# A change to a kernel

A Trainium2 kernel in raw Bass. Each change is traced through the code before it is run; then its result is given, and at the end why.

## The inputs

From the reference program:

~~~python
D_MODEL = 1024
BATCH = 1
SEQ = 256
DEPTH = 2
HEAD_DIM = 64
NA_HEADS = 8
DIFF_HEADS = 4
GQA_Q_HEADS = 8
GQA_KV_HEADS = 2
BRANCH_WIDTH = 512
N_BRANCHES = 3
D_FF = 2816
GRID_W = 64
NA_WIN_ROWS = 8
NA_WIN_COLS = 16
WINDOW = 128
BLOCK = 128
T5_BUCKETS = 32
T5_MAX_DIST = 128
T5_HEADS = DIFF_HEADS + GQA_Q_HEADS
NEG_INF = -1e30
EPS = 1e-6
PROJ_SPLITS = (
    NA_HEADS * HEAD_DIM, NA_HEADS * HEAD_DIM, NA_HEADS * HEAD_DIM,
    DIFF_HEADS * 2 * HEAD_DIM, DIFF_HEADS * 2 * HEAD_DIM, DIFF_HEADS * 2 * HEAD_DIM,
    GQA_Q_HEADS * HEAD_DIM, GQA_KV_HEADS * HEAD_DIM, GQA_KV_HEADS * HEAD_DIM,
)
W_IN_COLS = sum(PROJ_SPLITS)
PROJ_OFFSETS = tuple(sum(PROJ_SPLITS[:i + 1]) for i in range(len(PROJ_SPLITS) - 1))
CHUNK = 64
N_MEM = 256
N_A_LAYERS = DEPTH // 2
N_B_LAYERS = DEPTH - N_A_LAYERS
MAIN_WIDTH = 3 * D_MODEL // 4
MEM_WIDTH = D_MODEL // 4
MIX_WIDTH = MAIN_WIDTH + MEM_WIDTH
HG_HEAD_DIM = 128
HG_HEADS = MAIN_WIDTH // HG_HEAD_DIM
MEM_HEADS = 4
def setup_inputs(seed=0):
    out = dict(first_inputs(seed))
    for name, value in second_inputs(seed + 1).items():
        if name != "x":
            out[name + "_2"] = value
    return out
def setup_inputs(seed=0):
    import zlib
    import numpy as np
    out = dict(_drawn_inputs(seed))
    spreads = {}
    factors = {'b_gate': 8.0,
     'na_rpb': 3.627,
     'diff_subln_g': 3.693,
     'gqa_sink': 8.0,
     'ffn1_norm_2': 4.724,
     'mix_norm_2': 3.891,
     'mem_norm_2': 8.0,
     'mem_q_gain_2': 8.0,
     'mem_k_gain_2': 8.0,
     'hgrn_o_gain_2': 5.566,
     'fox_q_gain_2': 25.037,
     'kv_norm_2': 8.0,
     'fox_f_bias_2': 5.952,
     'fox_k_gain_2': 21.96,
     'ffn2_norm_2': 5.561}
    for name, (base, spread) in spreads.items():
        noise = np.random.default_rng([zlib.crc32(name.encode()), seed]).standard_normal(out[name].shape)
        drawn = base * np.exp(spread * noise) if base else spread * noise
        out[name] = __import__('jax').numpy.asarray(drawn.astype(out[name].dtype))
    for name, factor in factors.items():
        out[name] = (out[name] * factor).astype(out[name].dtype)
    return out
~~~

## The kernel

This version passes the check below. Parts that the changes do not touch are left out, as marked.

~~~python
import math
from contextlib import ExitStack
import numpy as np
import concourse.bass as bass
from concourse import mybir
F32 = mybir.dt.float32
F32R = mybir.dt.float32r
ALU = mybir.AluOpType
ACT = mybir.ActivationFunctionType
AX_X = mybir.AxisListType.X
P = 128
D_MODEL = 1024
SEQ = 256
# ... lines 14 to 17 left out
TT = SEQ // P
HD = 64
EPS = 1e-6
SCALE = HD ** -0.5
# ... lines 22 to 25 left out
AHEAD = 2
FFN_SLOTS = FT + FT // 2
C_ID, C_BLK, C_PRE, C_ONE, C_NAM, C_SEG, C_LEFT, C_HM, C_CAUS, C_HOT, C_GM, C_END = np.cumsum(
    [0, P, P, P, P, GRID_W, 7 * P, P, 7 * HD, TT * SEQ, 512, 512]).tolist()
R_NORM, R_FINAL, R_FFN1, R_MIX, R_MEM, R_KV, R_FFN2 = 0, 48, 56, 72, 88, 104, 112
R_BG, R_LB, R_HG, R_SUB, R_MQ, R_MK, R_FQ, R_FK, R_FB, R_BOTH, R_EPS = 0, 48, 54, 55, 57, 59, 61, 62, 63, 64, 72
def constants():
# ... lines 33 to 45 left out
    c[:, C_HM + 6 * HD:C_HM + 7 * HD] = np.tile(np.eye(HD), (2, 1))
# ... lines 47 to 76 left out
        self.fill = [0] * 8
        self.o = 0
        self.link = 0
    def use(self, bank):
        self.fill[bank] += 1
        return self.fill[bank]
# ... lines 83 to 91 left out
def mixed_transformer(nc, A, C, out):
# ... lines 93 to 115 left out
    MIX_STEPS = [6, 8, 9, 11, 12, 13, 15, 16, 18, 19, 21, 22, 24, 25, 26]
    V_SLOTS = {4: 0, 5: 2, 10: 4, 11: 6, 14: 8}
    MEM_UNITS = [("mem", j, j * P) for j in range(2)]
    FOX_UNITS = [("mem", j) for j in range(2)] + [("fox", j) for j in range(6)]
# ... lines 120 to 151 left out
    with ExitStack() as ctx:
# ... lines 153 to 162 left out
        sq = sb("sq", [P, KT, SEQ])
# ... lines 164 to 169 left out
        epsc = sb("epsc", [P, 1])
        memk = sb("memk", [P, DEPTH, 2, SEQ])
        memv = sb("memv", [P, DEPTH, TT, 2 * P])
        negm = sb("negm", [P, 2, 2, TT])
        ssum = sb("ssum", [P, 2, 2, TT])
# ... lines 175 to 181 left out
        qn = sb("qn", [P, 2, SEQ])
# ... lines 183 to 192 left out
        K = 1024
# ... lines 194 to 240 left out
        Lf = at("Lf", 30 * K, [P, 2, 2, TT, SEQ])
# ... lines 242 to 246 left out
        fln = at("fln", 44 * K, [P, TT, P])
# ... lines 248 to 250 left out
        ps = ctx.enter_context(nc.psum_tensor("ps", [P, 8, 512], F32))
# ... lines 252 to 269 left out
        filled = [sem(f"filled{i}") for i in range(8)]
        drained = [sem(f"drained{i}") for i in range(8)]
        l_ready, p_exp, p_ready = sem("l_ready"), sem("p_exp"), sem("p_ready")
        y_hi, y_lo = sem("y_hi"), sem("y_lo")
        qn_sq, qn_rs, qn_done = sem("qn_sq"), sem("qn_rs"), sem("qn_done")
# ... lines 275 to 372 left out
        def _(pool):
            n = Place()
            nc.gpsimd.memset(rows[:, :, :], 0.0).then_inc(zeroed, 1)
            nc.gpsimd.memset(epsc[:, :], EPS).then_inc(zeroed, 1)
# ... lines 377 to 384 left out
            pool.dma_start(lamp[:, :, :, :], bass.AP(lam.tensor, 0, [[0, P], [4 * HD, DEPTH], [HD, 4], [1, HD]])).then_inc(vec_in, 16)
# ... lines 386 to 396 left out
            for kind, *arg in PLAN:
                if kind == "mix":
                    l = arg[0]
                    s = 24 * l
                    for u, (what, j, _) in enumerate(MIX_UNITS):
                        for c in range(1 if what == "diff" else 2):
                            r = n_bias % 4
                            if n_bias >= 4:
                                pool.wait_ge(l_ready, freed[n_bias - 4])
# ... lines 406 to 433 left out
        def _(pe):
# ... lines 435 to 502 left out
            def slot(g, gr, e, er, rhs, nts=(0, 1), hooks=None, waits=None):
# ... lines 504 to 541 left out
            def qk_norm(src=qn, b=7):
                n.q += 1
                pe.wait_ge(qn_sq, n.q)
                fill(b)
                mm(ps[:, b, :], blk, src[:, :, :].rearrange("p a n -> p (a n)"), start=True, stop=True).then_inc(filled[b], 1)
            def unit_steps(units, L, PT, queries, keys, values, ready):
                turned = {}
                u0 = n.u
# ... lines 550 to 575 left out
                def turn(u, c):
                    if 0 <= u < len(units) and not (c and units[u][0] == "diff"):
                        if c == 0:
                            pe.wait_ge(p_ready, u0 + u + 1)
# ... lines 580 to 588 left out
            for kind, *arg in PLAN:
# ... lines 590 to 637 left out
                elif kind == "ffn":
# ... lines 639 to 656 left out
                    def gate_totals():
# ... lines 658 to 662 left out
                        mm(ps[:, 5, 12:24], pre, fln[:, 1, f12], start=False, stop=True).then_inc(filled[5], 1)
# ... lines 664 to 728 left out
                elif kind == "mix":
# ... lines 730 to 736 left out
                    for s in range(27):
                        step = MIX_STEPS.index(s) if s in MIX_STEPS else None
# ... lines 739 to 837 left out
                elif kind == "hgrn":
                    e0 = n.e
                    def head(what, hh, t):
                        if what == "turn":
                            pe.wait_ge(summed, e0 + 3 * (hh // 2) + 3)
                            pe.wait_ge(lf_done, hh // 2 + 1)
# ... lines 844 to 858 left out
                        elif what == "scores":
                            pe.wait_ge(hx_ready, 2 * hh + t + 1)
# ... lines 861 to 872 left out
                        elif what == "sums":
                            pe.wait_ge(hs_ready, hh + 1)
# ... lines 875 to 900 left out
                    for s in range(2, 13):
                        if s == 2:
                            qk_norm()
                        hooks = {2 * p + 1: (lambda p=p: turn_at(s, p)) for p in range(3)}
# ... lines 905 to 909 left out
                elif kind == "kv":
                    e0 = n.e
                    duo(n.g, n.e, hkv, h_in, 6)
                    for s in range(2, 7):
                        def between():
# ... lines 915 to 917 left out
                            if s in (3, 5):
                                qk_norm(qn if s == 3 else sq[:, 6:8, :])
                        slot(n.g + s, n.g + s, n.e + s, n.e + s, hkv, nts=(1,) if s == 6 else (0, 1), hooks={3: between})
                    n.g += 7
                    n.e += 7
                elif kind == "fox":
                    q0 = n.q
                    turned_fill, av_fill = {}, {}
                    def scores(u):
                        if not 0 <= u < len(FOX_UNITS):
                            return
                        what, j = FOX_UNITS[u]
                        pe.wait_ge(qn_done, q0 + u // 2 + 1)
                        queries, keys = (fqm[:, j, :], memk[:, 1, j, :]) if what == "mem" else (fq[:, j, :], fk[:, j, :])
                        for c in range(2):
                            rows_ = slice(HD * c, HD * c + HD)
                            fill(4 + c)
                            mm(ps[:, 4 + c, 0:SEQ], queries[rows_, P:], keys[rows_, :], start=True, stop=True)
                            m = SEQ if what == "mem" else P
                            mm(ps[:, 4 + c, SEQ:SEQ + m], queries[rows_, 0:P], keys[rows_, 0:m], start=True, stop=True)\
                                .then_inc(filled[4 + c], 1)
                    def turned(u):
                        if not 0 <= u < len(FOX_UNITS):
                            return
                        pe.wait_ge(p_ready, u0 + u + 1)
                        blocks = [(0, 1), (0, 0), (1, 1), (1, 0)] if FOX_UNITS[u][0] == "mem" else [(0, 1), (0, 0), (1, 0)]
                        for c in range(2):
                            fill(6 + c)
                            for i, (t, a) in enumerate(blocks):
                                last = nc.tensor.transpose(ps[:, 6 + c, i * P:(i + 1) * P], Lf[:, u % 2, c, a, t * P:(t + 1) * P], ident)
                            last.then_inc(filled[6 + c], 1)
                        turned_fill[u] = n.fill[6], n.fill[7]
                    def values(u):
                        if not 0 <= u < len(FOX_UNITS):
                            return
                        what, j = FOX_UNITS[u]
# ... lines 954 to 957 left out
                        v_ = memv[:, 1] if what == "mem" else fv
                        for c in range(2):
                            o = ps[HD * c:HD * c + HD, 2, 0:SEQ]
                            col = slice(j * P + HD * c, j * P + HD * c + HD)
                            pt = PTf[:, u % 2, c].rearrange("p t q -> p (t q)")
                            mm(o, v_[:, 0, col], pt[:, 0:SEQ], start=True, stop=False, skip_group_check=True)
                            m = 0 if what == "mem" else P
                            last = mm(o[:, m:], v_[:, 1, col], pt[:, SEQ:2 * SEQ - m], start=False, stop=True, skip_group_check=True)
                        last.then_inc(filled[2], 1)
                    u0 = n.u
                    narrow_duo(n.g, h, h_in, 6)
                    for s in range(2, 7):
                        i = 2 * (s - 3)
                        def norm_of(s_):
                            if s_ == 2:
                                pe.wait_ge(summed, n.e + 2)
                                qk_norm(qn, 3)
                            elif s_ in (3, 4):
                                qk_norm(qn if s_ == 3 else sq[:, 6:8, :], 3)
                        def third():
                            turned(i - 1)
                            norm_of(s)
# ... lines 980 to 986 stand in the diff
                    n.g += 7
                    n.e += 7
                    n.u += 8
                elif kind == "store":
# ... lines 991 to 998 left out
        def _(act_e):
# ... lines 1000 to 1002 left out
            def load_log():
                nc.scalar.preload_act_table_set("natural_log")
            def split(g, gr):
                if isinstance(g, int) and g >= TOTAL:
                    return
                act_e.wait_ge(raw_in[gr % RING], 4 * g + (16 - 4 * (gr % RING)))
                if not isinstance(g, int) or g >= RING:
                    act_e.wait_ge(slot_done, g - (RING - 1))
                fn(whi[:, gr % RING, :], raw[:, gr % RING, :], ACT.Copy).then_inc(hi_done, 1)
            stats_due = []
            def mean_log():
                n.use(4)
                act_e.wait_ge(filled[4], n.fill[4])
                if stats_due and stats_due[0] == "both":
                    fn(rstd[:, :], ps[:, 4, 0:SEQ], ACT.Ln, bias=gain(1, R_EPS), scale=1.0 / D_MODEL)
                    fn(rstdf[:, :], ps[:, 4, SEQ:], ACT.Ln, bias=epsc[:, 0:1], scale=1.0 / D_MODEL).then_inc(drained[4], 1)
                else:
                    fn(rstd[:, :], ps[:, 4, 0:SEQ], ACT.Ln, bias=epsc[:, 0:1], scale=1.0 / D_MODEL).then_inc(drained[4], 1)
            def mean_root():
                act_e.wait_ge(drained[4], n.fill[4])
                fn(rstd[:, :], rstd[:, :], ACT.Exp, scale=-0.5).then_inc(rstd_ready, 1)
                if stats_due.pop() == "both":
                    fn(rstdf[:, :], rstdf[:, :], ACT.Exp, scale=-0.5).then_inc(final_rstd, 1)
            def norm_pair(j, row, x=None, src=xT, dst=h):
                act_e.wait_ge(x_ready, (n.x if x is None else x) + j + 1)
                for k in (2 * j, 2 * j + 1):
                    last = fn(dst[:, k, 0:SEQ], src[:, k, :], ACT.Copy, scale=gain(0, row + k))
                last.then_inc(h_hi, 1)
            def squares(j, x=None):
                act_e.wait_ge(x_ready, (n.x if x is None else x) + j + 1)
                fn(sq[:, 2 * j:2 * j + 2, :], xT[:, 2 * j:2 * j + 2, :], ACT.Square).then_inc(sq_ready, 1)
            def copy_out(g, c, e, er, only=None):
# ... lines 1035 to 1040 left out
                if only is not None:
# ... lines 1042 to 1046 left out
            def rsqrt(dst, srcs, width, drains, done):
                load_log()
                for b, (d, src) in zip(drains, srcs):
                    act_e.wait_ge(filled[b], n.fill[b])
                    fn(d, src, ACT.Ln, bias=epsc[:, 0:1], scale=1.0 / width).then_inc(drained[b], 1)
                for b in drains:
                    act_e.wait_ge(drained[b], n.fill[b])
                fn(dst, dst, ACT.Exp, scale=-0.5).then_inc(done, 1)
            def qk_norm(src, ready):
                qk_squares(src, ready)
                qk_roots()
# ... lines 1058 to 1063 left out
            def qk_roots(dst=qn, b=7):
                n.use(b)
                flat = dst[:, :, :].rearrange("p a n -> p (a n)")
                rsqrt(flat, [(flat, ps[:, b, :])], HD, [b], qn_rs)
            def rows_out(dst, src, b=6, scale=1.0):
                n.use(b)
                act_e.wait_ge(filled[b], n.fill[b])
                fn(dst, src, ACT.Copy, scale=scale).then_inc(drained[b], 1)
            def unit_steps(units, L, PT, y, ytile):
                s0 = n.s
                def mid(k):
                    if k < len(units):
                        n.use(4)
                        n.use(5)
                        for c in range(2):
                            act_e.wait_ge(l_ready, s0 + 2 * k + c + 1)
                            if units[k][0] == "gqa":
                                fn(esnk[:, k % 2, c, :], esnk[:, k % 2, c, :], ACT.Exp)
                            for a in range(TT):
                                last = fn(L[:, k % 2, c, a, :], L[:, k % 2, c, a, :], ACT.Exp, bias=negm[:, k % 2, c, a:a + 1],
                                          accum_out=ssum[:, k % 2, c, a:a + 1])
                        last.then_inc(p_exp, 1)
# ... lines 1086 to 1104 left out
            for kind, *arg in PLAN:
                if kind == "start":
                    def token_sums(i):
                        act_e.wait_ge(nat_in[i], 16)
                        for t in range(TT):
                            fn(junk[:, :], natl[:, i, t, :], ACT.Square, accum_out=ssq[:, 2 * i + t:2 * i + t + 1]).then_inc(ssq_done, 1)
# ... lines 1111 to 1120 left out
                    fn(ssq[:, :], ssq[:, :], ACT.Ln, bias=epsc[:, 0:1], scale=1.0 / D_MODEL).then_inc(ssq_done, 1)
                    act_e.wait_ge(ssq_done, 5)
                    fn(ssq[:, :], ssq[:, :], ACT.Exp, scale=-0.5).then_inc(ssq_done, 1)
# ... lines 1124 to 1149 left out
                elif kind == "stats":
                    load_log()
# ... lines 1152 to 1159 left out
                elif kind == "ffn":
# ... lines 1161 to 1169 left out
                    def pair(i, j):
# ... lines 1171 to 1176 left out
                        split(g + 2 + AHEAD, gr + 2 + AHEAD)
                        act_e.wait_ge(prod_ready, q0 + i + 1)
                        fn(act[:, bass.ds(2 * i, 2), 0:SEQ], accT[:, (c + 1) % 2], ACT.Copy).then_inc(act_hi, 1)
                        if not isinstance(i, int) or i < FT // 2 - 1:
                            copy_out(g + 2, c, e + 2, er)
                            split(g + 3 + AHEAD, gr + 3 + AHEAD)
                    split(n.g + AHEAD, n.g + AHEAD)
                    copy_out(n.g, n.c, n.e, n.e)
                    split(n.g + 1 + AHEAD, n.g + 1 + AHEAD)
                    ring_loop(act_e, FT // 2, pair, peel=0 if q0 else 2)
                    if n.f == 0:
                        rows_out(memv[:, 1].rearrange("p t n -> p (t n)"), ps[:, 6, :])
                        load_log()
                        for l, b in enumerate((7, 5)):
                            n.use(b)
                            act_e.wait_ge(filled[b], n.fill[b])
                            fn(qm[:, l].rearrange("p a n -> p (a n)"), ps[:, b, :], ACT.Ln, bias=epsc[:, 0:1], scale=1.0 / HD)\
# ... lines 1194 to 1196 left out
                        fn(qm[:, :], qm[:, :], ACT.Exp, scale=-0.5).then_inc(mk_rs, 1)
                        act_e.wait_ge(lb_ready, 1)
                        for l in range(DEPTH):
                            fn(lamw[:, l, 2:4], lamw[:, l, 0:2], ACT.Exp)
                        fn(lbc[:, 1, :], lbc[:, 0, :], ACT.Exp).then_inc(small_exp, 1)
                    if arg[0] == 6:
                        act_e.wait_ge(fz_ready, 1)
                        fn(fz[:, 1, :], fz[:, 0, :], ACT.Abs).then_inc(fz_log, 1)
                        act_e.wait_ge(fz_log, 1)
                        fn(fz[:, 1, :], fz[:, 1, :], ACT.Exp, scale=-1.0).then_inc(fz_log, 1)
                        act_e.wait_ge(fz_log, 2)
# ... lines 1208 to 1214 stand in the diff
                    n.f += 1
                    if arg[0] == 4:
                        n.x += 4
# ... lines 1218 to 1228 stand in the diff
                                for j in pair:
                                    norm_pair(j, arg[1], dst=hkv if arg[0] == 5 else h)
                            if arg[0] != 7:
                                for j in pair:
                                    squares(j)
# ... lines 1234 to 1236 left out
                elif kind == "mix":
                    l = arg[0]
                    mid, end = unit_steps(MIX_UNITS, Lmix, PTmix, ymix, lambda k: k)
                    def gate(s):
                        if s >= 15:
                            t = accT[:, (n.c + s) % 2]
                            act_e.wait_ge(acc_free, n.e + s + 1)
                            for i in range(2):
                                last = fn(t[:, i, :], t[:, i, :], ACT.Tanh, scale=0.5,
                                          bias=gain(1, R_BG + 24 * l + 2 * (s - 15) + i))
# ... lines 1247 to 1249 left out
                    for s in range(27):
                        split(n.g + s + AHEAD, n.g + s + AHEAD)
                        gate(s - 1)
                        if s - 1 in V_SLOTS:
                            v = V_SLOTS[s - 1]
                            m = P if s == 15 else 2 * P
                            rows_out(vnat[:, :, v * P:v * P + m], ps[:, 6, 0:TT * m].rearrange("p (t n) -> p t n", t=TT))
# ... lines 1257 to 1269 left out
                elif kind == "branch":
                    Lw = Lmix[:, 0].rearrange("p c a n -> p (c a n)")
                    for s in range(6):
                        split(n.g + s + AHEAD, n.g + s + AHEAD)
# ... lines 1274 to 1285 left out
                            fn(mrg[:, j:j + 4, 0:SEQ], gates[:, 8 + j:12 + j, :], ACT.Copy).then_inc(h_hi, 2)
                    n.g += 6
                    n.e += 6
                    n.h += 1
                elif kind == "out":
# ... lines 1291 to 1298 stand in the diff
                                split(n.g + 2, n.g + 2)
                                split(n.g + 3, n.g + 3)
                            copy_out(n.g + s, n.c + s, n.e + s, n.e + s)
                            guard[(n.c + s) % 2] = (x_ready, n.x + s + 1)
                        if s == 2:
# ... lines 1304 to 1313 left out
                elif kind == "hgrn":
                    def head(what, hh, t):
                        if what == "turn":
                            rows_out(hnat[:, hh % 2].rearrange("p a n -> p (a n)"), ps[:, 2, :], 2)
                        elif what == "decay":
                            for b in range(2):
                                n.use(4 + b)
                                act_e.wait_ge(filled[4 + b], n.fill[4 + b])
                                fn(hD[:, t, 4 * b:4 * b + 4, :].rearrange("p a n -> p (a n)"), ps[:, 4 + b, :],
                                   ACT.Exp).then_inc(drained[4 + b], 1)
# ... lines 1324 to 1327 left out
                        elif what == "sums":
                            n.use(3)
                            act_e.wait_ge(filled[3], n.fill[3])
                            root = hroot if hh // 2 == 1 else sq[:, 6:8, :]
                            if hh == 4:
                                act_e.wait_ge(hn_mul, 1)
                            fn(sq[:, hh, :], ps[:, 3, P:3 * P], ACT.Copy)
                            fn(root[:, hh % 2, :], ps[:, 3, P:3 * P], ACT.Square).then_inc(drained[3], 1)
                        else:
                            root = hroot if hh == 1 else sq[:, 6:8, :]
# ... lines 1338 to 1353 left out
                    for s in range(13):
                        split(n.g + s + AHEAD, n.g + s + AHEAD)
# ... lines 1356 to 1368 left out
                        elif s:
                            load_log()
                            act_e.wait_ge(f_gate, hp + 1)
                            fn(hlf[:, hp % 2], hlf[:, hp % 2], ACT.Ln).then_inc(lf_done, 1)
                        turn_at(s, 3)
                        if s == 1:
                            qk_roots()
# ... lines 1376 to 1384 left out
                elif kind == "kv":
                    for s in range(7):
                        split(n.g + s + AHEAD, n.g + s + AHEAD)
                        if s == 4:
                            qk_roots()
                        if s in (4, 5):
                            v = 2 * P * (s - 4)
                            rows_out(fv[:, :, v:v + 2 * P], ps[:, 6, :].rearrange("p (t n) -> p t n", t=TT))
                        if s == 6:
                            qk_roots(sq[:, 6:8, :])
# ... lines 1395 to 1405 left out
                    n.e += 7
                    n.c += 7
                elif kind == "fox":
                    s0 = n.s
# ... lines 1410 to 1427 stand in the diff
                        m = 2 * SEQ if FOX_UNITS[u][0] == "mem" else SEQ + P
                        for c in range(2):
                            rows_out(PTf[:, u % 2, c].rearrange("p t q -> p (t q)")[:, 0:m], ps[:, 6 + c, 0:m], 6 + c)
                    def upper_out(u):
                        if not 0 <= u < len(FOX_UNITS):
                            return
                        what, j = FOX_UNITS[u]
                        n.use(2)
                        if what == "mem":
                            act_e.wait_ge(filled[2], n.fill[2])
                            fn(yf[:, 6 + j, 0:SEQ], ps[:, 2, 0:SEQ], ACT.Copy).then_inc(y_hi, 1)
                        else:
                            act_e.wait_ge(drained[2], n.fill[2])
                            fn(yf[:, j, 0:SEQ], sq[:, j, :], ACT.Copy).then_inc(y_hi, 1)
                    def step(i):
                        exps(i)
# ... lines 1444 to 1469 stand in the diff
                            fn(t, t, ACT.Tanh, scale=0.5).then_inc(z_post, 1)
                            n.post += 1
                    guard[:] = [None, None]
                    n.g += 7
# ... lines 1474 to 1484 left out
        def _(dve):
            n = Place()
            v = nc.vector
            def link(ins):
                n.link += 1
                ins.then_inc(dve_link, 1)
                dve.wait_ge(dve_link, n.link)
            def split(g, gr):
                if isinstance(g, int) and g >= TOTAL:
                    return
                dve.wait_ge(hi_done, g + 1)
                v.tensor_tensor(wlo[:, gr % RING, :], raw[:, gr % RING, :], whi[:, gr % RING, :].bitcast(F32), ALU.subtract)\
                    .then_inc(lo_done, 1)
            def acc(er):
                return ps[:, 2 * (er % 2):2 * (er % 2) + 2, 0:SEQ]
            def add_up(dst, c, e, er, cr=None, scaled=True, root=None):
                dve.wait_ge(acc_copied, c + 1)
                v.tensor_tensor(dst, acc(er), accT[:, (c if cr is None else cr) % 2], ALU.add).then_inc(summed, 1)
# ... lines 1503 to 1505 left out
                if root is None:
                    dve.wait_ge(rstd_ready, n.n)
                v.tensor_tensor(dst, dst, rstd2 if root is None else root, ALU.mult).then_inc(acc_free, 1)
# ... lines 1509 to 1515 left out
            def sum_squares(j, weighted=False):
                n.squares += 1
                dve.wait_ge(sq_ready, n.squares)
                if weighted:
                    for i in range(2):
# ... lines 1521 to 1523 left out
                        else:
                            ins = v.scalar_tensor_tensor(sqw[:, i, :], sq[:, k, :], gain(1, R_BOTH + k), sqw[:, i, :], ALU.mult, ALU.add)
                    link(ins)
# ... lines 1527 to 1532 left out
            def qk_norm(dst, g_col, src=qn, b=7):
                n.q += 1
                n.use(b)
                dve.wait_ge(qn_rs, n.q)
                v.scalar_tensor_tensor(dst, dst, g_col, src[:, :, :], ALU.mult, ALU.mult).then_inc(qn_done, 1)
# ... lines 1538 to 1540 left out
            def unit_steps(units, L, y, ytile, layer=0):
                u0, s0 = n.u, n.s
                turned = {}
                def mid(k):
                    if 0 <= k - 3 < len(units) and units[k - 3][0] != "diff":
                        lower_part(k - 3)
                    if k < len(units):
                        kind, j, _ = units[k]
                        for c in range(2):
# ... lines 1550 to 1559 left out
                            else:
# ... lines 1561 to 1570 left out
                                ins = v.scalar_tensor_tensor(L[:, k % 2, c], src.rearrange("p (a n) -> p a n", a=TT), SCALE,
# ... lines 1572 to 1582 left out
                            ins.then_inc(l_ready, 1)
                def end(k):
# ... lines 1585 to 1589 left out
                    if k < len(units):
                        kind = units[k][0]
                        dve.wait_ge(p_exp, u0 + k + 1)
# ... lines 1593 to 1601 left out
                        if kind == "diff":
                            link(ins)
                            for a in range(TT):
                                ins = v.scalar_tensor_tensor(L[:, k % 2, 0, a, :], L[:, k % 2, 1, a, :], r[:, 1, a:a + 1],
# ... lines 1606 to 1646 left out
            for kind, *arg in PLAN:
                if kind == "start":
# ... lines 1649 to 1674 left out
                    v.memset(ssum[:, 0, 0, :], 0.0).then_inc(drained[3], 1)
# ... lines 1676 to 1691 left out
                    v.memset(ssum[:, 0, 1, :], 0.0).then_inc(drained[5], 1)
# ... lines 1693 to 1715 left out
                elif kind == "ffn":
# ... lines 1717 to 1744 left out
                    def gate_rows(heads):
                        for hh in heads:
# ... lines 1747 to 1749 left out
                            for a in range(TT):
                                ins = v.scalar_tensor_tensor(fb[:, hh, a, :], ps[:, b, 0:SEQ], fdn[:, 1 - a, hh:hh + 1], caus[:, a, :],
# ... lines 1752 to 1757 left out
                    for s in range(FT // 2):
# ... lines 1759 to 1769 left out
                        if arg[0] == 4 and 1 <= s <= 4:
                            dve.wait_ge(final_rstd, 1)
                            for k in (2 * s - 2, 2 * s - 1):
                                ins = v.scalar_tensor_tensor(xT[:, k, :], xT[:, k, :], gain(0, R_FINAL + k), rstdf[:, :],
# ... lines 1774 to 1797 left out
                elif kind == "mix":
# ... lines 1799 to 1806 left out
                    for s in range(27):
# ... lines 1808 to 1822 left out
                        elif s == 14:
# ... lines 1824 to 1826 left out
                            for g_ in range(2):
                                src = slice(HD * g_, HD * g_ + HD)
                                for half in range(2):
                                    v.tensor_tensor(kdup[HD * half:HD * half + HD, g_, :], ps[src, b, 0:SEQ],
# ... lines 1831 to 1846 left out
                elif kind == "branch":
                    Lw = Lmix[:, 0].rearrange("p c a n -> p (c a n)")
                    d4 = sq[:, 4:8, :].rearrange("p a n -> p (a n)")
                    for s in range(6):
                        split(n.g + s + AHEAD, n.g + s + AHEAD)
# ... lines 1852 to 1870 left out
                        v.memset(ssum[:, 0, 0, :], 0.0).then_inc(acc_free, 1)
                        if s >= 2:
                            dve.wait_ge(summed, n.e + s + 1)
                            g0_ = gates[:, j:j + 4, :]
                            if i == 2:
                                link(v.tensor_tensor(g0_, g0_, gt, ALU.add))
# ... lines 1877 to 1882 left out
                    n.e += 6
                    n.h += 1
                elif kind == "out":
                    if arg[0] == 3:
                        gates_of(2)
# ... lines 1888 to 1896 stand in the diff
                        if arg[0] == 3:
                            dve.wait_ge(slot_done, n.g + s + 1)
                            src = ps[:, FOX_OUT_BANKS[s], :].rearrange("p (a n) -> p a n", a=2)
                            v.tensor_tensor(x2, x2, src, ALU.add).then_inc(x_ready, 1)
                            if s:
                                dve.wait_ge(summed, e)
                            v.memset(ssum[:, 0, 0, :], 0.0).then_inc(summed, 1)
                        else:
# ... lines 1905 to 1910 left out
                            v.memset(ssum[:, 0, 0, :], 0.0).then_inc(acc_free, 1)
# ... lines 1912 to 1918 left out
                    if arg[0] == 3:
                        dve.wait_ge(summed, n.e + 4)
                        v.memset(ssum[:, 0, 0, :], 0.0).then_inc(acc_free, 11)
# ... lines 1922 to 1926 left out
                elif kind == "hgrn":
                    def head(what, hh, t):
                        if what == "turn":
                            n.use(2)
                        elif what == "decay":
# ... lines 1932 to 1934 left out
                            if t == 0:
                                dve.wait_ge(z_post, n.post0 + 2 * (hh // 2) + 2)
                            kt = hk[:, hh, t * P:(t + 1) * P]
                            qt = hq[:, hh, t * P:(t + 1) * P]
                            over = lambda x, m: bass.AP(x.tensor, x.offset, [x.ap[0], [0, m], [1, P]])
                            m = 7 if t else 8
                            link(v.tensor_tensor(hxk[:, t, 0:m, :], hD[:, t, 0:m, :], over(kt, m), ALU.mult))
                            m = 8 if t else 7
                            v.tensor_tensor(hD[:, t, 0:m, :], hD[:, t, 0:m, :], over(qt, m), ALU.mult).then_inc(hx_ready, 1)
                        elif what == "scores":
# ... lines 1945 to 1947 left out
                            if hh and t == 0:
                                dve.wait_ge(filled[3], n.sums)
                            v.tensor_copy(hrect[0:HD, t, :], ps[0:HD, b, 7 * HD:])
                            v.tensor_tensor(hmul[:, :], ps[:, b, 0:7 * HD], hcst[:, 8 * P:], ALU.mult).then_inc(drained[b], 1)
# ... lines 1952 to 1958 left out
                            dve.wait_ge(hs_half, 2 * hh + t + 1)
# ... lines 1960 to 1993 left out
                    for s in range(13):
# ... lines 1995 to 2011 left out
                        if s and part == 0:
                            dve.wait_ge(z_post, n.post)
                            for i in range(2):
                                hh = 2 * hp + i
                                link(v.tensor_scalar(t[:, i, :], t[:, i, :], lbc[:, 3, hh:hh + 1], lbc[:, 2, hh:hh + 1],
# ... lines 2017 to 2019 left out
                        if s == 1:
                            qk_norm(hqm[:, :, :], gain(1, R_MQ))
# ... lines 2022 to 2027 left out
                    v.memset(ssum[:, 0, 0, :], 0.0).then_inc(acc_free, 13)
# ... lines 2029 to 2033 left out
                elif kind == "kv":
                    for s in range(7):
                        split(n.g + s + AHEAD, n.g + s + AHEAD)
                        if s == 4:
                            qk_norm(fk[:, 0:2, :], gain(1, R_FK))
                        elif s == 6:
                            qk_norm(fk[:, 2:4, :], gain(1, R_FK), sq[:, 6:8, :])
# ... lines 2041 to 2047 left out
                        else:
# ... lines 2049 to 2055 left out
                            link(v.tensor_scalar(fz[:, 2, :], fz[:, 0, :], 0.0, None, ALU.min))
# ... lines 2057 to 2061 left out
                elif kind == "fox":
                    u0, p0 = n.u, n.post
                    turned_fill = {}
                    def logits(u):
                        if not 0 <= u < len(FOX_UNITS):
                            return
                        what, j = FOX_UNITS[u]
                        for c in range(2):
                            b = 4 + c
                            n.use(b)
                            dve.wait_ge(filled[b], n.fill[b])
                            if c == 0 and u >= 2:
# ... lines 2074 to 2083 stand in the diff
                                ins = v.tensor_tensor_reduce(Lf[:, u % 2, c, a, 0:m], ps[:, b, a * SEQ:a * SEQ + m],
                                                             fb[:, 2 * j + c, a, 0:m], -SCALE, 3e38, ALU.add, ALU.min,
                                                             negm[:, u % 2, c, a:a + 1])
                            ins.then_inc(drained[b], 1)
# ... lines 2088 to 2094 stand in the diff
                            for a in range(TT):
                                m = P if a and FOX_UNITS[u][0] == "fox" else SEQ
                                pt = Lf[:, u % 2, c, a, 0:m]
                                ins = v.tensor_scalar(pt, pt, r[:, c, a:a + 1], None, ALU.mult)
                        ins.then_inc(p_ready, 1)
                        turned_fill[u] = n.use(6), n.use(7)
                    def gated(u):
                        if not 0 <= u < len(FOX_UNITS):
                            return
                        what, j = FOX_UNITS[u]
# ... lines 2105 to 2109 left out
                    def lower_part(u):
                        if not 0 <= u < len(FOX_UNITS):
                            return
                        what, j = FOX_UNITS[u]
                        n.y_hi += 1
                        dve.wait_ge(y_hi, n.y_hi)
                        yt = yf[:, 6 + j if what == "mem" else j, :]
                        src = ps[:, 2, 0:SEQ] if what == "mem" else sq[:, j, :]
                        v.tensor_tensor(yt[:, SEQ:], src, yt[:, 0:SEQ].bitcast(F32), ALU.subtract)\
                            .then_inc(drained[2] if what == "mem" else y_lo, 1)
# ... lines 2120 to 2149 stand in the diff
                    n.s += 4
                    n.u += 8
                elif kind == "store":
                    for b in (0, 2):
                        n.use(4 + b)
# ... lines 2155 to 2182 left out
~~~

## The check

Each version is built for the chip and then run in the instruction-level simulator with its race detector on. The run must end, and the outputs must be finite and agree with the reference within bounds. A version can fail by a data race, a semaphore race, a deadlock, NaN or inf, wrong values, a read of memory that it has not written, or a refusal by the build. The simulator fills memory that was never written with NaN and refuses most reads of bytes that still belong to an earlier tile.

## Change 1, to the kernel above

~~~diff
--- before.py
+++ after.py
@@ -980,7 +980,7 @@
                         hooks = {1: lambda: scores(i), 2: lambda: values(i - 2), 3: third,
                                  5: lambda: scores(i + 1), 6: lambda: values(i - 1)}
                         if s == 2:
-                            hooks = {3: third, 5: lambda: qk_norm(sq[:, 6:8, :])}
+                            hooks = {2: third, 3: lambda: qk_norm(sq[:, 6:8, :])}
                         narrow_slot(n.g + s, n.e + s, s, h, hooks)
                         if s > 2:
                             turned(i)
@@ -1208,7 +1208,11 @@
                         load_log()
                         fn(fz[:, 1, :], fz[:, 1, :], ACT.Ln, bias=one[:, 0:1]).then_inc(fz_log, 1)
                         rows_out(fv[:, :, 4 * P:6 * P], ps[:, 6, :].rearrange("p (t n) -> p t n", t=TT))
+                        rows_out(fln[:, :, :].rearrange("p t n -> p (t n)"), ps[:, 6, 0:SEQ], scale=-1.0 / SCALE)
                         qk_roots()
+                        n.use(5)
+                        for hh in range(12):
+                            n.use(4 + hh % 4)
                     n.g += FT
                     n.e += FT
                     n.c += FT
@@ -1218,11 +1222,6 @@
                     for s in range(FT // 2):
                         if s:
                             split(n.g + s + AHEAD, n.g + s + AHEAD)
-                        if arg[0] == 6 and s == 1:
-                            rows_out(fln[:, :, :].rearrange("p t n -> p (t n)"), ps[:, 6, 0:SEQ], scale=-1.0 / SCALE)
-                            n.use(5)
-                            for hh in range(12):
-                                n.use(4 + hh % 4)
                         if s in (5, 10):
                             pair = (s // 5 * 2 - 2, s // 5 * 2 - 1)
                             if arg[1] is not None:
@@ -1291,8 +1290,8 @@
                     if arg[0] == 3:
                         turned(7)
                         upper_out(6)
+                        upper_out(7)
                         split(n.g + 3, n.g + 3)
-                        upper_out(7)
                     for s in range(4):
                         if arg[0] < 3:
                             if s == 0:
@@ -1410,18 +1409,22 @@
                     def exps(u):
                         if not 0 <= u < len(FOX_UNITS):
                             return
-                        mem = FOX_UNITS[u][0] == "mem"
                         for c in range(2):
                             n.use(4 + c)
-                            if mem:
+                            if FOX_UNITS[u][0] == "mem":
                                 act_e.wait_ge(l_ready, s0 + 2 * u + c + 1)
+                                for a in range(TT):
+                                    last = fn(Lf[:, u % 2, c, a, :], ps[:, 4 + c, a * SEQ:(a + 1) * SEQ], ACT.Exp, scale=SCALE,
+                                              bias=negm[:, u % 2, c, a:a + 1], accum_out=ssum[:, u % 2, c, a:a + 1])
+                                last.then_inc(drained[4 + c], 1)
                             else:
                                 act_e.wait_ge(drained[4 + c], n.fill[4 + c])
-                            for a in range(TT):
-                                m = P if a and not mem else SEQ
-                                last = fn(Lf[:, u % 2, c, a, 0:m], Lf[:, u % 2, c, a, 0:m], ACT.Exp, bias=negm[:, u % 2, c, a:a + 1],
-                                          scale=1.0 if mem else -1.0, accum_out=ssum[:, u % 2, c, a:a + 1])
-                        last.then_inc(p_exp, 1)
+                                for a in range(TT):
+                                    m = P if a else SEQ
+                                    last = fn(Lf[:, u % 2, c, a, 0:m], Lf[:, u % 2, c, a, 0:m], ACT.Exp, scale=-1.0,
+                                              bias=negm[:, u % 2, c, a:a + 1], accum_out=ssum[:, u % 2, c, a:a + 1])
+                                if c:
+                                    last.then_inc(p_exp, 1)
                     def turned(u):
                         if not 0 <= u < len(FOX_UNITS):
                             return
@@ -1444,26 +1447,35 @@
                         turned(i - 1)
                         upper_out(i - 2)
                     for s in range(7):
-                        split(n.g + s + AHEAD, n.g + s + AHEAD)
                         if s == 0:
+                            split(n.g + 2, n.g + 2)
                             mean_log()
                             mean_root()
                             qk_squares(fqm[:, :, :], (summed, n.e + 1), free=1)
                         elif s == 1:
                             qk_squares(fq[:, 0:2, :], (summed, n.e + 2), sq[:, 6:8, :], 1)
+                            split(n.g + 3, n.g + 3)
                         elif s == 2:
-                            qk_roots(qn, 3)
-                            qk_roots(sq[:, 6:8, :])
+                            load_log()
+                            for d, b in ((qn, 3), (sq[:, 6:8, :], 7)):
+                                act_e.wait_ge(filled[b], n.use(b))
+                                fn(d[:, :, :].rearrange("p a n -> p (a n)"), ps[:, b, :], ACT.Ln, bias=epsc[:, 0:1],
+                                   scale=1.0 / HD).then_inc(drained[b], 1)
+                            for d, b in ((qn, 3), (sq[:, 6:8, :], 7)):
+                                act_e.wait_ge(drained[b], n.fill[b])
+                                fn(d[:, :, :], d[:, :, :], ACT.Exp, scale=-0.5).then_inc(qn_rs, 1)
+                            split(n.g + 4, n.g + 4)
                             qk_squares(fq[:, 2:4, :], (summed, n.e + 3), free=1)
                         else:
                             step(2 * s - 6)
                             if s < 5:
                                 qk_roots((qn, sq[:, 6:8, :])[s - 3], 3)
+                            if s == 6:
+                                split(n.g + 8, n.g + 8)
                             step(2 * s - 5)
+                            split(n.g + (9 if s == 6 else s + 2), n.g + (9 if s == 6 else s + 2))
                         if s == 3:
                             qk_squares(fq[:, 4:6, :], (summed, n.e + 4), sq[:, 6:8, :], 1)
-                        if s == 6:
-                            split(n.g + 9, n.g + 9)
                         if s >= 4:
                             act_e.wait_ge(summed, n.e + s + 1)
                             t = accT[:, s % 2]
@@ -1888,9 +1900,10 @@
                         lower_part(5)
                         gated(6)
                         lower_part(6)
-                        split(n.g + 3, n.g + 3)
                         gated(7)
                         lower_part(7)
+                        split(n.g + 2, n.g + 2)
+                        split(n.g + 3, n.g + 3)
                     for s in range(4):
                         c, e = n.c + s, n.e + s
                         x2 = xT[:, 2 * s:2 * s + 2, :]
@@ -2074,10 +2087,9 @@
                                 for b2, f2 in zip((6, 7), turned_fill[u - 2]):
                                     dve.wait_ge(filled[b2], f2)
                             if what == "mem":
-                                v.tensor_scalar(Lf[:, u % 2, c].rearrange("p a n -> p (a n)"), ps[:, b, :], SCALE, None, ALU.mult)\
-                                    .then_inc(drained[b], 1)
-                                dve.wait_ge(drained[b], n.fill[b])
-                                v.tensor_reduce(negm[:, u % 2, c, :], Lf[:, u % 2, c], AX_X, ALU.max, negate=True).then_inc(l_ready, 1)
+                                m = negm[:, u % 2, c, :]
+                                link(v.tensor_reduce(m, ps[:, b, :].rearrange("p (a n) -> p a n", a=TT), AX_X, ALU.max, negate=True))
+                                v.tensor_scalar(m, m, SCALE, None, ALU.mult).then_inc(l_ready, 1)
                                 continue
                             for a in range(TT):
                                 m = P if a else SEQ
@@ -2088,7 +2100,11 @@
                     def scaled(u):
                         if not 0 <= u < len(FOX_UNITS):
                             return
-                        dve.wait_ge(p_exp, u0 + u + 1)
+                        if FOX_UNITS[u][0] == "mem":
+                            for b in (4, 5):
+                                dve.wait_ge(drained[b], n.fill[b])
+                        else:
+                            dve.wait_ge(p_exp, u0 + u - 1)
                         r = rinv[:, u % 2]
                         link(v.reciprocal(r, ssum[:, u % 2]))
                         for c in range(2):
@@ -2120,30 +2136,33 @@
                     def gates_of(p):
                         dve.wait_ge(z_post, p0 + p + 1)
                         v.tensor_scalar(fg[:, 2 * p:2 * p + 2, :], accT[:, p % 2], 0.5, 0.5, ALU.mult, ALU.add).then_inc(gate_done, 1)
-                    def step(i):
+                    def step(i, g=None):
                         lower_part(i - 3)
                         logits(i)
+                        if g is not None:
+                            split(g, g)
                         gated(i - 2)
                         scaled(i)
                     for s in range(7):
-                        split(n.g + s + AHEAD, n.g + s + AHEAD)
+                        if s == 0:
+                            split(n.g + 2, n.g + 2)
                         if s == 2:
                             qk_norm(fqm[:, :, :], gain(1, R_MQ + 1), qn, 3)
                             qk_norm(fq[:, 0:2, :], gain(1, R_FQ), sq[:, 6:8, :])
                         if s >= 3:
                             if s >= 5:
                                 gates_of(s - 5)
-                            step(2 * s - 6)
+                            step(2 * s - 6, n.g + s + 1)
+                            step(2 * s - 5, n.g + 8 if s == 6 else None)
                             if s < 5:
                                 qk_norm(fq[:, 2 * s - 4:2 * s - 2, :], gain(1, R_FQ), (qn, sq[:, 6:8, :])[s - 3], 3)
-                            step(2 * s - 5)
                         dst = fqm[:, :, :] if s == 0 else fq[:, 2 * s - 2:2 * s, :] if s < 4 else accT[:, s % 2]
                         src = ps[:, 2 * s:2 * s + 2, 0:SEQ] if s < 2 else ps[:, s % 2, :].rearrange("p (a n) -> p a n", a=2)
                         dve.wait_ge(slot_done, n.g + s + 1)
                         dve.wait_ge(rstd_ready, n.n)
                         v.tensor_tensor(dst, src, rstd2, ALU.mult).then_inc(summed, 1)
-                        if s == 6:
-                            split(n.g + 9, n.g + 9)
+                        if s == 1:
+                            split(n.g + 3, n.g + 3)
                     n.post += 3
                     n.g += 7
                     n.e += 7
~~~

### Trace

1. The diff in order.
 - PE, fox `s == 2`: `third` moves from hook 3 to hook 2, and `qk_norm(sq[:, 6:8, :])` on bank 7 from hook 5 to hook 3.
 - ACT, ffn 6: the `fln` copy out of bank 6 moves before `qk_roots()`, and its `n.use` bookkeeping goes right after `qk_roots()`.
 - ACT, out 3: `upper_out(7)` goes before `split(n.g + 3)`.
 - ACT `exps`: mem units read banks 4 and 5 directly, write `Lf`, and increment `drained`; only fox units increment `p_exp`.
 - ACT fox loop: splits are placed anew, and the `s == 2` roots are merged over banks 3 and 7.
 - DVE, out 3: two splits after `lower_part(7)`.
 - DVE `logits`: mem units reduce from PSUM, then scale `negm`.
 - DVE `scaled`: waits on `drained[4]` and `drained[5]`, or on `p_exp` at `u0 + u - 1`.
 - DVE fox loop: splits move inside `step`, and `qk_norm` goes after the second step.

2. Split sequence on ACT, with g for `n.g`. It runs s=0: g+2; s=1: g+3; s=2: g+4; s=3: g+5; s=4: g+6; s=5: g+7; s=6: g+8 and g+9; out: old g+7+3 = g+10. The old order was g+2..g+8, g+9, g+10. No slot is skipped or doubled.

3. Split sequence on DVE. It runs s=0: g+2; s=1: g+3; `step(2*s - 6, n.g + s + 1)`: g+4, g+5, g+6, g+7 for s=3..6; `step(7, n.g + 8)`: g+8; out: g+9, g+10. The order is the same, so `hi_done >= g + 1` and the `lo_done` counts still name the same slot.

4. Does a late split starve PE? Slot 3 needs g+3, made at DVE s=1 after `summed`; ACT makes its half after `qk_squares` has waited for that same `summed`, which DVE increments before its split. Slot 4 needs g+4: DVE makes it after `logits(0)`, whose scores are hook 1 of PE slot 3. Slot 5 needs g+5 after `logits(2)`, scores at slot 4 hook 1. Slot 6 needs g+6 after `logits(4)`, hook 1 of slot 5. Out slot 0 needs g+7 after `logits(6)`, and out slot 1 needs g+8 after `logits(7)`, hook 5 of slot 6. Each producer needs only an earlier PE slot, so no cycle appears here.

5. Does DVE's wait for `hi_done` inside `step` close a cycle? For g+8 ACT must finish `step(6)`: `upper_out(4)` waits for `drained[2]` from `gated(4)`, which is in DVE `step(6)`, before `step(7)`. For g+7 ACT must finish `step(5)`, whose `upper_out(3)` needs `gated(3)` in DVE `step(5)`. Both are earlier. Closed.

6. Splits in out 3. DVE g+9 now follows `gated(7)` and `lower_part(7)`; the latter needs ACT `upper_out(7)`, now ahead of ACT's g+10 split, and ACT's g+9 is already made. PE's `values(7)` for the out kind is in left-out lines. It would have to precede out slot 2, the first that uses g+9. Nothing printed contradicts that.

7. Merged roots at `s == 2`. ACT now waits for both `filled[3]` and `filled[7]` before any `qn_rs`. PE issues both normalising matmuls at hooks 2 and 3; they wait for `qn_sq` from ACT s=0 and s=1, and for `summed n.e + 2`. None needs `qn_rs`. Bank 3 held slot 1's result; `summed n.e + 2` releases it before the matmul. The exps wait on `drained[3]` and `drained[7]`, so each Ln is complete. `qn_rs` rises for `qn` first, then `sq`, the order in which DVE consumes them. `n.use` returns the new count, so the wait value is right.

8. DVE `qk_norm` after the second step. At s=3 `step(1)` needs scores(1), which waits for `q0 + 1`, and ACT `exps(1)`, which follows `qk_roots(qn, 3)`; that needs PE hook 3. None needs the third `qn_done`. Scores(4) needs `q0 + 3`, given at DVE s=3; scores(6) needs `q0 + 4`, given at s=4, before PE reaches slot 6's scores. ACT `qk_squares` at s=3 waits for `summed n.e + 4`, after that `qk_norm`, with nothing of DVE s=3 needing it. Closed.

9. Mem logits. DVE reduces bank 4+c to -max, `link` waits for completion, then `m * SCALE` gives -SCALE*max and increments `l_ready`. ACT computes exp(SCALE*x - SCALE*max): the same value as before. The link also answers the Trainium skill's Vector engine warning that DRAIN does not make a same-engine read-after-write safe.

10. Could ACT and DVE meet in one PSUM bank, which the Trainium skill's PSUM page calls a collision even for two reads? For c=0 the reduce of bank 4 is complete before `l_ready`; DVE then reads bank 5 while ACT reads bank 4. PE's next fill awaits `drained`, now from ACT's last read. One increment per fill remains, since DVE's own increment is removed.

11. `Lf` and `ssum`. For u=0 and 1, ACT writes `Lf` after `l_ready`, which follows the point where DVE used to write it, so earlier users stay ordered behind it. `Lf` is written full width, 2 x 256 per c. At u=2 DVE waits for `turned_fill[0]` before writing slot 0. `scaled(0)` waits for `drained[4]` and `drained[5]` at DVE's current `n.fill`, which `logits(0)` has just advanced; ACT's second activation of each c carries the increment and ScalarE is strict FIFO. `ssum` is covered.

12. `p_exp` counts. Fox u=2 waits for u0+1, the first fox increment; u=7 waits for u0+6, the sixth. Each is placed on c=1's last activation. Mem contributes none. `l_ready` still gains 4, matching `n.s += 4`. A later user of `p_exp` would be off by two, but the code's out index 3 belongs to fox and no stage after it uses `p_exp`. Closed.

13. ffn 6. Bank uses on ACT were 6, 7, 6, 5, then 4..7 three times; now 6, 6, 7, 5, then the same. Per-bank counts are equal, so the `fln` wait has the same value and the same PE write behind it. Could it deadlock? ACT already made hi splits for down slots 0, 1 and 2 (`split(g + 2 + AHEAD)` of the last pair), so PE does not lack the hi halves of these slots while ACT waits. A cycle would need DVE to await `qn_rs` before finishing `fz`, or PE to place the transposes after slot 2. Those lines are left out.

14. Weighing. The riskiest new access is ACT's direct read of banks 4 and 5 with `negm`; `link` plus `l_ready` closes it before the read and `drained` after. Residual doubt lies in the hidden DVE order in ffn 6 and PE's out order. No printed line yields a fault, so the forecast is a pass.

Verdict before the run: it passes the check (chance of passing: 82 in 100).

### Result

The version passed the check. It also gave the right result on a Trainium2 chip.

## Why change 1 passed

A near version deadlocked:

~~~text
DeadlockException: Deadlock detected!
simulate(): machine quiescent with 6 timeline(s) still parked — deadlock:
  Core 0: DVE waits for ACT, ACT waits for DVE.
  The program has branches, so an instruction said to be still to come may never run.
  Core 0: DVE is stuck at I-17978 (TensorTensor, kernel.py:1508): hi_done (Sem104) is 336 and must be >= 337. ACT I-14456 (Activation, kernel.py:1011) would add 1, but comes 3 instructions after I-14452, where ACT is stuck; 24 more instructions would add to it.
[cut]
~~~

From that version to this one:

~~~diff
--- before.py
+++ after.py
@@ -2145,6 +2145,6 @@
                         scaled(i)
                     for s in range(7):
-                        if s < 2:
-                            split(n.g + s + AHEAD, n.g + s + AHEAD)
+                        if s == 0:
+                            split(n.g + 2, n.g + 2)
                         if s == 2:
                             qk_norm(fqm[:, :, :], gain(1, R_MQ + 1), qn, 3)
@@ -2162,4 +2162,6 @@
                         dve.wait_ge(rstd_ready, n.n)
                         v.tensor_tensor(dst, src, rstd2, ALU.mult).then_inc(summed, 1)
+                        if s == 1:
+                            split(n.g + 3, n.g + 3)
                     n.post += 3
                     n.g += 7
~~~

The easiest place to break is the split of ring slot `n.g + 3` in the fox stage. ACT at `s == 1` first runs `qk_squares(fq[:, 0:2, :], (summed, n.e + 2), ...)` and only then `split(n.g + 3, n.g + 3)`, which raises `hi_done`. DVE makes that `summed` increment with `v.tensor_tensor(dst, src, rstd2, ALU.mult).then_inc(summed, 1)`, and its own split begins with `dve.wait_ge(hi_done, g + 1)`. The DVE split must therefore come after the sum, which is where `if s == 1: split(n.g + 3, n.g + 3)` puts it.

The near version had `if s < 2: split(n.g + s + AHEAD, ...)` at the top of the trip. At `s == 1` DVE waited for the hi half of `n.g + 3` while ACT still needed the `summed` increment that DVE had queued behind its wait. The message fits: `hi_done` is 336 and must be at least 337, and I-14456, which would add 1, comes 3 instructions after the ACT instruction that is stuck. The printed part of the message says that ACT waits for DVE but does not name the semaphore; `(summed, n.e + 2)` in the `qk_squares` call just before ACT's split fits it. The rule comes from the code: each engine runs its stream in order, so a wait must not precede the increment that its producer needs.

At `s == 0` both engines split first, so no such cycle arises.

The trace in hindsight. Step 4 decided it: ACT makes slot 3's half after waiting for `summed`, "which DVE increments before its split". That is the order whose reversal deadlocked the near version. Recounts agree: splits run from g+2 to g+10 on both engines, fox `p_exp` waits run from u0+1 to u0+6, and ffn 6 keeps three uses each of the relevant rotation over banks 4 to 7. Step 6 rested on the unseen place of PE's `values(7)`, step 12 on the unseen plan after out 3, and step 13 on unseen DVE and PE order in ffn 6. The pass settles those doubts for the simulator, and the chip run gave the right result too.

To carry over. When splits or other paired work are moved on two engines, write both streams in order for each trip and check that the consumer's wait comes after every increment that the producer needs before its own half.
